# A change to a kernel

A Trainium2 kernel in Tile for eight cores. Each change is traced through the code before it is run; then its result is given, and at the end why.

## The inputs

From the reference program:

~~~python
D_MODEL = 1024
BATCH = 1
SEQ = 2048
DEPTH = 2
CHUNK = 64
PLE_DIM = 256
N_A = DEPTH // 2
N_B = DEPTH - N_A
POOL_WINDOWS = (2, 4, 8, 16)
N_POOL_GROUPS = len(POOL_WINDOWS)
POOL_GROUP_DIM = D_MODEL // N_POOL_GROUPS
POOL_WMAX = max(POOL_WINDOWS)
SB_HEADS = 16
SB_HEAD_DIM = D_MODEL // SB_HEADS
SB_SCALE = SB_HEAD_DIM ** -0.5
Q_BLOCK = 128
EPS = 1e-6
kernel_name = "yoco_pool_stickbreaking_hybrid"
_drawn_inputs = setup_float32
def setup_float32(seed: int = 0) -> dict:
    key = jax.random.key(0)
    ks = jax.random.split(key, 20)
    D, C = D_MODEL, POOL_GROUP_DIM
    f32 = jnp.float32
    def nrm(k, shape, fan_in, gain=1.0):
        return jax.random.normal(k, shape, f32) * (gain * fan_in ** -0.5)
    def gain(k, shape):
        return 1.0 + 0.05 * jax.random.normal(k, shape, f32)
    return {
        "x": jax.random.normal(ks[0], (BATCH, SEQ, D), f32),
        "p": jax.random.normal(ks[1], (DEPTH, BATCH, SEQ, PLE_DIM), f32),
        "a_norm": gain(ks[2], (N_A, D)),
        "a_w_in": nrm(ks[3], (N_A, D, 2 * D), D),
        "a_w_group": nrm(ks[4], (N_A, N_POOL_GROUPS, C, C), C),
        "a_scale": gain(ks[5], (N_A, D)),
        "a_w_out": nrm(ks[6], (N_A, D, D), D, 0.5),
        "kv_norm": gain(ks[7], (D,)),
        "w_kv": nrm(ks[8], (D, 2 * D), D),
        "k_norm": gain(ks[9], (SB_HEAD_DIM,)),
        "b_norm": gain(ks[10], (N_B, D)),
        "b_w_in": nrm(ks[11], (N_B, D, 2 * D), D),
        "b_q_norm": gain(ks[12], (N_B, SB_HEAD_DIM)),
        "b_w_out": nrm(ks[13], (N_B, D, D), D, 0.5),
        "ple_w": nrm(ks[14], (DEPTH, PLE_DIM, D), PLE_DIM, 0.5),
        "ple_gate_w": nrm(ks[15], (DEPTH, D, D), D),
    }
def setup_float32(seed=0):
    import zlib
    import numpy as np
    out = dict(_drawn_inputs(seed))
    spreads = {}
    factors = {'a_norm': 3.169,
     'a_scale': 4.426,
     'kv_norm': 6.002,
     'k_norm': 8.0,
     'b_norm': 5.954,
     'b_q_norm': 8.0}
    for name, (base, spread) in spreads.items():
        noise = np.random.default_rng([zlib.crc32(name.encode()), seed]).standard_normal(out[name].shape)
        drawn = base * np.exp(spread * noise) if base else spread * noise
        out[name] = __import__('jax').numpy.asarray(drawn.astype(out[name].dtype))
    for name, factor in factors.items():
        out[name] = (out[name] * factor).astype(out[name].dtype)
    return out
def setup_inputs():
    return {k: jnp.asarray(v).astype(jnp.bfloat16) for k, v in setup_float32(0).items()}
~~~

## The kernel

This version passes the check below.

~~~python
import numpy as np
import ml_dtypes
import concourse.bass as bass
import concourse.tile as tile
from concourse import mybir
from contextlib import ExitStack
F32 = mybir.dt.float32
BF16 = mybir.dt.bfloat16
F16 = mybir.dt.float16
I32 = mybir.dt.int32
ACT = mybir.ActivationFunctionType
ALU = mybir.AluOpType
AX = mybir.AxisListType
PSUM = bass.MemoryType.PSUM
D = 1024
KT = 8
EPS = 1e-6
NC = 8
GROUPS = [list(range(8))]
WINDOWS = (2, 4, 8, 16)
def input_shard_spec() -> dict[str, tuple]:
    return {}
SEG = 64
ORD = (0, 4, 1, 5, 2, 6, 3, 7)
def _band_tables():
    t = np.arange(128)[None, :]
    s = np.arange(128)[:, None]
    k = np.arange(16)[:, None]
    th = np.arange(16)[None, :]
    def one(first, segs):
        size = 128 // segs
        main = np.zeros((128, 4, 128), np.float32)
        halo = np.zeros((32, 4, segs, 16), np.float32)
        out = np.zeros((128, 640), np.float32)
        for g, w in enumerate(WINDOWS):
            cnt = np.minimum(t + 1, w) if first else np.full_like(t, w)
            main[:, g] = np.where((s <= t) & (s > t - w) & (s // size == t // size), 1.0 / cnt, 0.0) - (s == t)
            if not first:
                for x in range(segs):
                    lo = 16 * (x + 2 - segs)
                    halo[lo:lo + 16, g, x] = np.where(k - 16 > th - w, 1.0 / w, 0.0)
        out[:, 0:512] = main.reshape(128, 512)
        out[:32, 512:512 + 64 * segs] = halo.reshape(32, 64 * segs)
        return out
    return np.concatenate([one(c == 0, 1) for c in range(NC)] + [one(False, 2)], axis=0)
def _const_table():
    ident = np.eye(128, dtype=np.float32)
    flip = ident[::-1].copy()
    swap = np.roll(ident, SEG, axis=0)
    flip64 = flip @ swap
    p = np.arange(128)[:, None]
    c = np.arange(128)[None, :]
    mask = np.where(c <= p, -1e30, 0.0)
    step = np.where(p == c + 1, 1.0, 0.0) - ident
    ones = np.where(p == 0, 1.0, 0.0) + 0.0 * c
    edge = np.where((p == 0) & (c == 127), 1.0, 0.0)
    bf = np.concatenate([mask, swap @ mask, ident], axis=1).astype(ml_dtypes.bfloat16).view(np.uint16)
    hf = np.concatenate([ident, flip, flip64, swap, step, ones, edge, swap @ step, swap @ ones, swap @ edge],
                        axis=1).astype(np.float16).view(np.uint16)
    return np.concatenate([bf, hf], axis=1).view(ml_dtypes.bfloat16)
def kernel(tc: tile.TileContext, ins: dict, outs: list) -> None:
    nc = tc.nc
    out = outs[0]
    bands_d = nc.inline_tensor(_band_tables().astype(np.float16), name="bands")
    const_d = nc.inline_tensor(_const_table(), name="consts")
    pid = nc.sync.partition_id()
    outer, stage_a = ExitStack(), ExitStack()
    def pool(es, name, bufs, **kw):
        return es.enter_context(tc.tile_pool(name=name, bufs=bufs, **kw))
    cp = pool(outer, "const", 1)
    kp = pool(outer, "keep", 1)
    sp = pool(outer, "small", 2)
    b1p = pool(outer, "b1", 2)
    bk = pool(outer, "b1keep", 1)
    psB = pool(outer, "psB", 2, space=PSUM)
    wa = pool(stage_a, "wA", 1)
    aa = pool(stage_a, "actA", 1)
    psA = pool(stage_a, "psA", 3, space=PSUM)
    consts = cp.tile([128, 13 * 128], BF16, name="consts_sb")
    nc.scalar.dma_start(out=consts[:, 256:512], in_=const_d[:, 256:512])
    ident = consts[:, 256:384]
    masks = [consts[:, 128 * n:128 * n + 128] for n in range(2)]
    (ident16, flip16, flip64, swap16, step16, ones16, edge16, step16s, ones16s, edge16s) = [
        consts[:, 128 * n:128 * n + 128].bitcast(F16) for n in range(3, 13)]
    band_sb = [cp.tile([128, 640], F16, name=f"band{h}") for h in range(2)]
    grow = cp.tile([32, 128], BF16, name="grow")
    hrow = cp.tile([2, 128], BF16, name="hrow")
    for n, src in enumerate([ins["a_norm"][0, :], ins["a_scale"][0, :], ins["b_norm"][0, :], ins["kv_norm"][:]]):
        nc.scalar.dma_start(out=grow[8 * n:8 * n + 8, :], in_=src.rearrange("(kt p) -> kt p", p=128))
    x_sb = [aa.tile([128, D], BF16, name=f"x{h}") for h in range(2)]
    xh_sb = [aa.tile([128, D], BF16, name=f"xo{h}", tag=f"sg{h}") for h in range(2)]
    warm = cp.tile([128, 1], F32, name="warm")
    nc.vector.memset(warm[:], 0.0)
    nc.scalar.activation(warm[:], warm[:], ACT.Sigmoid)
    for h in range(2):
        for q in range(1, 4):
            nc.gpsimd.memset(xh_sb[h][32 * q:32 * q + 32, :], 0.0)
    def rows(dst, src, h):
        if h == 0:
            nc.sync.dma_start(out=dst[:, :], in_=src[bass.ds(pid * 128, 128), :])
        else:
            for x in range(2):
                nc.sync.dma_start(out=dst[64 * x:64 * x + 64, :], in_=src[bass.ds(pid * 64 + 1024 + 512 * x, 64), :])
    def load_x(h):
        rows(x_sb[h], ins["x"][0], h)
        if h == 0:
            prev = (pid + 15) % 16
            nc.sync.dma_start(out=xh_sb[h][0:32, :], in_=ins["x"][0, bass.ds(prev * 128 + 96, 32), :])
        else:
            for x in range(2):
                nc.sync.dma_start(out=xh_sb[h][16 * x:16 * x + 16, :],
                                  in_=ins["x"][0, bass.ds(pid * 64 + 1008 + 512 * x, 16), :])
    def load_w(p_, src, cols, name, splits=1, after=None):
        w = p_.tile([128, src.shape[0] // 128, cols], BF16, tag=name, name=name)
        v = src.rearrange("(kt p) n -> p kt n", p=128)
        step = cols // splits
        for s in range(splits):
            ld = nc.sync.dma_start(out=w[:, :, s * step:(s + 1) * step], in_=v[:, :, s * step:(s + 1) * step])
            if after is not None:
                tc.add_manual_dep(ld.ins, after.ins.name,
                                  mybir.DependencyInfo(mybir.DependencyClass.Sync, mybir.DependencyReason.DATA),
                                  reason="load behind the exchange")
        return w
    load_x(0)
    nc.sync.dma_start(out=band_sb[0][:], in_=bands_d[bass.ds(pid * 128, 128), :])
    w_in = wa.tile([128, KT, 2048], BF16, name="w_in")
    w_in_v = ins["a_w_in"][0].rearrange("(kt p) n -> p kt n", p=128)
    for s in range(4):
        nc.sync.dma_start(out=w_in[:, :, s * 512:(s + 1) * 512], in_=w_in_v[:, :, s * 512:(s + 1) * 512])
        if s == 0:
            load_x(1)
            nc.sync.dma_start(out=band_sb[1][:], in_=bands_d[1024:1152, :])
    w_grp = wa.tile([128, 4, 2, 256], BF16, name="w_grp")
    nc.sync.dma_start(out=w_grp[:], in_=ins["a_w_group"][0].rearrange("g (ct p) d -> p g ct d", p=128))
    w_out = load_w(wa, ins["a_w_out"][0], D, "w_out", 2)
    nc.sync.dma_start(out=consts[:, 512:], in_=const_d[:, 512:])
    nc.sync.dma_start(out=consts[:, 0:256], in_=const_d[:, 0:256])
    p_sb = []
    for h in range(2):
        pt = aa.tile([128, 256], BF16, name=f"p0{h}")
        rows(pt, ins["p"][0, 0], h)
        p_sb.append(pt)
    for n, src in enumerate([ins["k_norm"].rearrange("(o h p) -> o h p", o=1, h=1),
                             ins["b_q_norm"].rearrange("o (h p) -> o h p", h=1)]):
        nc.sync.dma_start(out=hrow[n:n + 1, :].rearrange("o (h p) -> o h p", h=2), in_=src.to_broadcast([1, 2, 64]))
    ple0 = load_w(wa, ins["ple_w"][0], D, "ple0")
    gate0 = load_w(wa, ins["ple_gate_w"][0], D, "gate0", 2)
    w4r = bk.tile([128, KT, 512], BF16, name="w4r", tag="kv")
    w4 = kp.tile([128, KT, 512], F16, name="w4")
    for n, (src, off) in enumerate([
        (ins["b_w_in"][0], 0), (ins["w_kv"], 0), (ins["w_kv"], 1024), (ins["b_w_in"][0], 1024),
    ]):
        v = src.rearrange("(kt p) n -> p kt n", p=128)
        nc.sync.dma_start(out=w4r[:, :, n * 128:(n + 1) * 128], in_=v[:, :, bass.ds(pid * 128 + off, 128)])
    ple1 = load_w(kp, ins["ple_w"][1], D, "ple1")
    p1_sb = []
    for h in range(2):
        pt = kp.tile([128, 256], BF16, name=f"p1{h}")
        rows(pt, ins["p"][1, 0], h)
        p1_sb.append(pt)
    zeros = cp.tile([128, 1], F32, name="zeros")
    nc.gpsimd.memset(zeros[:], 0.0)
    gps0 = psA.tile([128, 1024], BF16, tag="d0", name="gT")
    nc.tensor.transpose(gps0[:, 0:32], grow[:], ident[0:32, 0:32])
    gains = cp.tile([128, 32], F32, name="gains")
    nc.vector.tensor_copy(gains[:], gps0[:, 0:32])
    a_norm, a_scale = gains[:, 0:8], gains[:, 8:16]
    def rsqrt(ss, n, inv, tag):
        v = sp.tile([128, n], F32, name="rs_v", tag=f"{tag}v")
        nc.vector.tensor_scalar(v[:], ss, inv, EPS, op0=ALU.mult, op1=ALU.add)
        y = sp.tile([128, n], I32, name="rs_y", tag=f"{tag}y")
        nc.vector.tensor_scalar(y[:], v[:].bitcast(I32), -0.5, float(0x5F3759DF), op0=ALU.mult, op1=ALU.add)
        yf = y[:].bitcast(F32)
        t = sp.tile([128, n], F32, name="rs_t", tag=f"{tag}t")
        for _ in range(2):
            nc.vector.scalar_tensor_tensor(t[:], yf, -0.5, v[:], op0=ALU.mult, op1=ALU.mult)
            nc.vector.tensor_tensor(t[:], t[:], yf, op=ALU.mult)
            nc.vector.scalar_tensor_tensor(yf, t[:], 1.5, yf, op0=ALU.add, op1=ALU.mult)
        return yf
    def transposes(src, perm, dst_ps, n=KT):
        for kt in range(n):
            nc.tensor.transpose(dst_ps[:, kt * 128:(kt + 1) * 128], src[:, kt * 128:(kt + 1) * 128], perm)
    class Stream:
        def __init__(self, act, ps, sfx):
            self.act, self.ps, self.sfx = act, ps, sfx
            self.n = 0
        def sb(self, shape, dtype, tag, name=None):
            self.n += 1
            return self.act.tile(shape, dtype, tag=f"{tag}{self.sfx}", name=f"{name or tag}{self.sfx}_{self.n}")
        def d(self, dtype=F32):
            self.n += 1
            return self.ps.tile([128, 512 if dtype == F32 else 1024], dtype, tag=f"d{self.sfx}",
                                name=f"d{self.sfx}_{self.n}")
    def gate_stage(S, xa, pt, ple, gate, res, ev=None, add=None):
        xab = S.sb([128, D], BF16, "xab")
        nc.scalar.copy(xab[:], xa[:])
        tps = S.d(BF16)
        transposes(xab, ident, tps)
        xaT = S.sb([128, KT, 128], BF16, "pooT")
        if ev is None:
            nc.vector.tensor_copy(xaT[:].rearrange("p a b -> p (a b)"), tps[:])
        else:
            nc.scalar.copy(xaT[:].rearrange("p a b -> p (a b)"), tps[:])
        pps = S.d(BF16)
        transposes(pt, ident, pps, 2)
        pT = S.sb([128, 2, 128], BF16, "pT")
        nc.scalar.copy(pT[:].rearrange("p a b -> p (a b)"), pps[:, 0:256])
        for n in range(2):
            sl = slice(n * 512, (n + 1) * 512)
            gps = S.d()
            for kt in range(KT):
                nc.tensor.matmul(gps[:], lhsT=xaT[:, kt, :], rhs=gate[:, kt, sl], start=kt == 0, stop=kt == KT - 1)
            sg = S.sb([128, 512], F32, "sg")
            nc.scalar.activation(sg[:], gps[:], ACT.Sigmoid)
            lps = S.d()
            for kt in range(2):
                nc.tensor.matmul(lps[:], lhsT=pT[:, kt, :], rhs=ple[:, kt, sl], start=kt == 0, stop=kt == 1)
            nc.vector.tensor_tensor(sg[:], lps[:], sg[:], op=ALU.mult)
            (add or nc.vector).tensor_tensor(res[:, sl], xa[:, sl], sg[:], op=ALU.add)
    def phase_a(h, S):
        stat = cp.tile([128, 2], F32, name=f"statA{h}")
        nc.vector.memset(stat[:], 1.0)
        junk = S.sb([128, D], BF16, "xab")
        junk2 = S.sb([128, D], BF16, "hn")
        nc.vector.tensor_tensor_reduce(junk[:], x_sb[h][:], x_sb[h][:], 1.0, 0.0, ALU.mult, ALU.add, stat[:, 0:1])
        nc.scalar.activation(junk2[0:32, :], xh_sb[h][0:32, :], ACT.Square, accum_out=stat[0:32, 1:2])
        rA = rsqrt(stat[:], 2, 1.0 / D, f"rA{h}")
        segs = 1 + h
        hw = 640 + 64 * segs
        bs = S.sb([128, 768], F16, "xs")
        nc.vector.tensor_scalar(bs[:, 0:512], band_sb[h][:, 0:512], rA[:, 0:1], None, op0=ALU.mult)
        nc.vector.tensor_scalar(bs[:, 640:hw], band_sb[h][:, 512:hw - 128], rA[:, 1:2], None, op0=ALU.mult)
        nc.vector.tensor_scalar(bs[:, 512:640], ident16, rA[:, 0:1], None, op0=ALU.mult)
        hpT = S.sb([128, KT, 512], F16, "hpT")
        for kt in range(KT):
            ps = S.d()
            nc.tensor.matmul(ps[:], lhsT=x_sb[h][:, kt * 128:(kt + 1) * 128], rhs=bs[:, 0:512],
                             start=True, stop=False, skip_group_check=True)
            nc.tensor.matmul(ps[:].rearrange("p (g t) -> p g t", g=4 * segs)[:, :, 0:16],
                             lhsT=xh_sb[h][:, kt * 128:(kt + 1) * 128],
                             rhs=bs[:, 640:hw].rearrange("p (g t) -> p g t", g=4 * segs),
                             start=False, stop=True, skip_group_check=True)
            if kt % 2:
                nc.scalar.activation(hpT[:, kt, :], ps[:], ACT.Copy, scale=a_norm[:, kt:kt + 1])
            else:
                nc.vector.tensor_scalar(hpT[:, kt, :], ps[:], a_norm[:, kt:kt + 1], None, op0=ALU.mult)
        hT = S.sb([128, KT, 128], F16, "hT")
        for q in range(2):
            tps = S.d()
            for kt in range(4 * q, 4 * q + 4):
                nc.tensor.matmul(tps[:, (kt % 4) * 128:(kt % 4) * 128 + 128], lhsT=x_sb[h][:, kt * 128:(kt + 1) * 128],
                                 rhs=bs[:, 512:640], start=True, stop=True)
            nc.vector.tensor_tensor(hT[:, 4 * q:4 * q + 4, :], tps[:].rearrange("p (a b) -> p a b", a=4),
                                    a_norm[:, 4 * q:4 * q + 4].unsqueeze(2).to_broadcast([128, 4, 128]), op=ALU.mult)
        pooT = S.sb([128, KT, 128], F16, "pooT")
        for half in range(2):
            ps = S.d()
            for c in range(4):
                ct = half * 4 + c
                for kt in range(KT):
                    nc.tensor.matmul(ps[:, c * 128:(c + 1) * 128], lhsT=w_in[:, kt, ct * 128:(ct + 1) * 128],
                                     rhs=hpT[:, kt, (ct // 2) * 128:(ct // 2 + 1) * 128],
                                     start=kt == 0, stop=kt == KT - 1)
            nc.scalar.copy(pooT[:, half * 4:half * 4 + 4, :].rearrange("p a b -> p (a b)"), ps[:])
        zs = S.sb([128, KT, 128], F16, "zs")
        for half in range(2):
            ps = S.d()
            for c in range(4):
                ct = half * 4 + c
                for kt in range(KT):
                    nc.tensor.matmul(ps[:, c * 128:(c + 1) * 128],
                                     lhsT=w_in[:, kt, 1024 + ct * 128:1024 + (ct + 1) * 128],
                                     rhs=hT[:, kt, :], start=kt == 0, stop=kt == KT - 1)
            zsl = zs[:, half * 4:half * 4 + 4, :]
            nc.scalar.activation(zsl.rearrange("p a b -> p (a b)"), ps[:], ACT.Sigmoid)
            for c in range(4):
                ct = half * 4 + c
                nc.vector.scalar_tensor_tensor(zs[:, ct, :], ps[:, c * 128:(c + 1) * 128],
                                               a_scale[:, ct:ct + 1], zs[:, ct, :], op0=ALU.mult, op1=ALU.mult)
        yT = S.sb([128, KT, 128], F16, "hT")
        for half in range(2):
            ps = S.d()
            for c in range(4):
                dt_ = half * 4 + c
                g, dd = dt_ // 2, dt_ % 2
                for ct in range(2):
                    nc.tensor.matmul(ps[:, c * 128:(c + 1) * 128], lhsT=w_grp[:, g, ct, dd * 128:(dd + 1) * 128],
                                     rhs=pooT[:, 2 * g + ct, :], start=ct == 0, stop=ct == 1)
            nc.vector.tensor_tensor(yT[:, half * 4:half * 4 + 4, :].rearrange("p a b -> p (a b)"), ps[:],
                                    zs[:, half * 4:half * 4 + 4, :].rearrange("p a b -> p (a b)"), op=ALU.mult)
        xa = S.sb([128, D], F32, "xa")
        for n in range(2):
            ps = S.d()
            for kt in range(KT):
                nc.tensor.matmul(ps[:], lhsT=yT[:, kt, :], rhs=w_out[:, kt, n * 512:(n + 1) * 512],
                                 start=kt == 0, stop=kt == KT - 1)
            nc.vector.tensor_tensor(xa[:, n * 512:(n + 1) * 512], ps[:], x_sb[h][:, n * 512:(n + 1) * 512], op=ALU.add)
        x1 = kp.tile([128, D], F32, name=f"x1{h}")
        gate_stage(S, xa, p_sb[h], ple0, gate0, x1)
        return x1
    def phase_a_tail(h, S, x1):
        st = sp.tile([128, 1], F32, name=f"st{h}", tag=f"st{h}")
        junk = S.sb([128, D], BF16, "xab")
        nc.scalar.activation(junk[:], x1[:], ACT.Square, accum_out=st[:])
        r1 = rsqrt(st[:], 1, 1.0 / D, f"r1{h}")
        xn = S.sb([128, D], F16, "hn")
        nc.vector.tensor_scalar(xn[:], x1[:], r1[:, 0:1], None, op0=ALU.mult)
        tps = S.d(F16)
        transposes(xn, flip16, tps)
        xs = kp.tile([128, D], F16, name=f"xs{h}")
        nc.scalar.copy(xs[:], tps[:])
        return xs
    def exchange(dst, src, pattern, kind):
        with tc.collective(replica_groups=GROUPS, shared_outs=[dst], sems=1) as cc:
            (recv,) = cc.sems
            inc = cc.remote_dma_broadcast_einops(dst, src, remote_sem=recv, **{kind: pattern})
            cc.wait_inc(recv, inc, acquire=[dst], expected_ns=6500)
    for n in range(4):
        for kt in range(KT):
            gi = 16 if n in (0, 3) else 24
            nc.gpsimd.tensor_scalar(w4[:, kt, n * 128:(n + 1) * 128], w4r[:, kt, n * 128:(n + 1) * 128],
                                    gains[:, gi + kt:gi + kt + 1], 1.0, op0=ALU.mult, op1=ALU.mult)
    kvz = bk.tile([128, 3, 16, 128], F16, name="kv", tag="kv")
    kT, vv, zz = kvz[:, 0], kvz[:, 1], kvz[:, 2]
    qp = bk.tile([128, 16, 2, 128], F16, name="qp")
    qkn = [bk.tile([128, 2, 3, 128], F16, name=f"qkn{n}") for n in range(2)]
    for n in range(2):
        nc.gpsimd.memset(qkn[n][:], 0.0)
    xall = [kp.tile([128, 8, D], F16, name="xall0", tag="xall0"), None]
    x1s = [None, None]
    def rsqrt_ops(eng, ss, n, inv, tag):
        v = sp.tile([128, n], F32, name="rs_v", tag=f"{tag}v")
        y = sp.tile([128, n], I32, name="rs_y", tag=f"{tag}y")
        t = sp.tile([128, n], F32, name="rs_t", tag=f"{tag}t")
        yf = y[:].bitcast(F32)
        ops = [
            lambda: eng.tensor_scalar(v[:], ss, inv, EPS, op0=ALU.mult, op1=ALU.add),
            lambda: eng.tensor_scalar(y[:], v[:].bitcast(I32), -0.5, float(0x5F3759DF), op0=ALU.mult, op1=ALU.add),
        ]
        if eng is nc.gpsimd:
            ops.append(lambda: eng.tensor_scalar(v[:], v[:], -0.5, None, op0=ALU.mult))
        for _ in range(2):
            if eng is nc.gpsimd:
                ops += [
                    lambda: eng.tensor_tensor(t[:], yf, yf, op=ALU.mult),
                    lambda: eng.tensor_tensor(t[:], t[:], v[:], op=ALU.mult),
                    lambda: eng.tensor_scalar(t[:], t[:], 1.5, None, op0=ALU.add),
                    lambda: eng.tensor_tensor(yf, t[:], yf, op=ALU.mult),
                ]
            else:
                ops += [
                    lambda: eng.scalar_tensor_tensor(t[:], yf, -0.5, v[:], op0=ALU.mult, op1=ALU.mult),
                    lambda: eng.tensor_tensor(t[:], t[:], yf, op=ALU.mult),
                    lambda: eng.scalar_tensor_tensor(yf, t[:], 1.5, yf, op0=ALU.add, op1=ALU.mult),
                ]
        return ops, yf
    class B1:
        def __init__(self, g):
            self.g = g
            self.raw = b1p.tile([128, 2, 256], F32, name=f"raw{g}", tag="raw")
            self.sq = b1p.tile([128, 2, 256], F32, name=f"sq{g}", tag="sq", bufs=1)
            self.ps, self.sgz = [None, None], [None, None]
        def mm(self, a, part):
            i = 2 * self.g + a
            if part == 0:
                self.ps[a] = psB.tile([128, 512], F32, tag="d", name=f"b{self.g}{a}")
            for kt in range(4 * part, 4 * part + 4):
                if i < 8:
                    lhsT = xall[0][:, i, kt * 128:(kt + 1) * 128]
                else:
                    lhsT = self.rows[a][:, kt * 128:(kt + 1) * 128]
                self.last = nc.tensor.matmul(self.ps[a][:], lhsT=lhsT,
                                             rhs=w4[:, kt, :], start=kt == 0, stop=kt == KT - 1)
        def pack(self, a):
            i = 2 * self.g + a
            r, c = 2 * (i % 4), 64 if i < 12 else 0
            self.rows = getattr(self, "rows", {})
            self.rows[a] = pa.tile([128, D], F16, name=f"rows{i}", tag="rows", bufs=2)
            nc.gpsimd.tensor_copy(self.rows[a][:].rearrange("p (k r c) -> p k r c", k=KT, r=2),
                                  xall[1][:, r:r + 2, :].rearrange("p r (k c) -> p k r c", k=KT)[:, :, :, c:c + 64])
        def evac(self, a, eng):
            ps, slot = self.ps[a], 15 - 2 * self.g - a
            nc.scalar.copy(self.raw[:, a, :], ps[:, 0:256])
            if eng is nc.vector:
                nc.scalar.activation(self.sq[:, a, :], ps[:, 0:256], ACT.Square)
            nc.scalar.copy(kvz[:, 1:3, slot, :], ps[:, 256:512].rearrange("p (b c) -> p b c", b=2))
            self.sgz[a] = b1p.tile([128, 128], F32, name=f"sgz{self.g}{a}", tag="sgz")
            nc.scalar.activation(self.sgz[a][:], ps[:, 384:512], ACT.Sigmoid)
        def spread(self, a, eng):
            slot, raw = 15 - 2 * self.g - a, self.raw[:, a, :]
            if eng is not nc.vector:
                eng.tensor_tensor(self.sq[:, a, :], raw, raw, op=ALU.mult)
            (nc.gpsimd if self.g > 2 else eng).tensor_tensor(zz[:, slot, :], zz[:, slot, :], self.sgz[a][:], op=ALU.mult)
        def chain(self, eng):
            ssum = sp.tile([128, 8], F32, name=f"ssum{self.g}", tag="ssum")
            ops, rr = rsqrt_ops(eng, ssum[:], 8, 1.0 / 64, "rq")
            self.rr = rr.rearrange("p (a g) -> p a g", a=2)
            return [lambda: nc.vector.tensor_reduce(ssum[:], self.sq[:].rearrange("p a (g d) -> p (a g) d", d=64),
                                                    axis=AX.X, op=ALU.add)] + ops
        def norm(self, eng):
            qk = qkn[self.g % 2]
            for a in range(2):
                flat = qk[:, a].rearrange("p b c -> p (b c)")
                eng.tensor_tensor(
                    flat.rearrange("p (g d) -> p g d", d=64)[:, 0:4:3, :],
                    self.raw[:, a, 0:128].rearrange("p (g d) -> p g d", d=64),
                    self.rr[:, a, 0:2].unsqueeze(2).to_broadcast([128, 2, 64]), op=ALU.mult)
                eng.tensor_tensor(
                    qk[:, a, 2, :].rearrange("p (g d) -> p g d", d=64),
                    self.raw[:, a, 128:256].rearrange("p (g d) -> p g d", d=64),
                    self.rr[:, a, 2:4].unsqueeze(2).to_broadcast([128, 2, 64]), op=ALU.mult)
        def transpose(self):
            self.tps = psB.tile([128, 1024], F16, tag="d", name=f"bt{self.g}")
            for a in range(2):
                for w in range(3):
                    nc.tensor.transpose(self.tps[:, (a * 4 + w) * 128:(a * 4 + w + 1) * 128],
                                        qkn[self.g % 2][:, a, w, :], swap16 if w == 2 and self.g > 3 else ident16)
        def diff(self):
            self.dps = psT.tile([128, 512], F32, tag="t", name=f"dv{self.g}")
            for a in range(2):
                slot, o = 15 - 2 * self.g - a, self.dps[:, (1 - a) * 128:(2 - a) * 128]
                nc.tensor.matmul(o, lhsT=step16 if slot > 7 else step16s, rhs=vv[:, slot, :], start=a == 0, stop=slot == 15,
                                 skip_group_check=True)
                if slot < 15:
                    nc.tensor.matmul(o, lhsT=edge16 if slot > 6 else edge16s, rhs=vv[:, slot + 1, :], start=False, stop=True,
                                     skip_group_check=True)
        def keep_diff(self):
            lo = 14 - 2 * self.g
            nc.scalar.copy(dv[:, lo:lo + 2, :].rearrange("p a b -> p (a b)"), self.dps[:, 0:256])
        def place(self):
            t4 = self.tps[:].rearrange("p (a w t) -> p a w t", a=2, w=4)
            for a in range(2):
                slot = 15 - 2 * self.g - a
                nc.scalar.copy(qp[:, slot], t4[:, a, 0:2, :])
                self.placed = nc.scalar.activation(kT[:, slot, :], t4[:, a, 2, :], ACT.Copy, scale=gqk[:])
        def project_now(self):
            for a in range(2):
                self.mm(a, 0)
                self.mm(a, 1)
                self.evac(a, nc.vector)
                self.spread(a, nc.vector)
            for op in self.chain(nc.vector):
                op()
            self.norm(nc.vector)
    S0, S1 = Stream(aa, psA, "0"), Stream(aa, psA, "1")
    x1s[0] = phase_a(0, S0)
    xs0 = phase_a_tail(0, S0, x1s[0])
    hps = psB.tile([128, 1024], BF16, tag="d", name="hT_")
    nc.tensor.transpose(hps[:, 0:2], hrow[:], ident[0:2, 0:2])
    hg = cp.tile([128, 2], F32, name="hg")
    nc.vector.tensor_copy(hg[:], hps[:, 0:2])
    gqk = cp.tile([128, 1], F32, name="gqk")
    nc.vector.tensor_tensor(gqk[:], hg[:, 0:1], hg[:, 1:2], op=ALU.mult)
    exchange(xall[0][:], xs0[:], "R p f -> S p R f", "repeat")
    x1s[1] = phase_a(1, S1)
    b1s = [B1(0)]
    b1s[0].project_now()
    with tc.issue_after(b1s[0].last.ins):
        xs1 = phase_a_tail(1, S1, x1s[1])
    stage_a.close()
    rt = dict(reuse_waits="tile")
    bp = pool(outer, "B", 1, **rt)
    pP = pool(outer, "attP", 5, **rt)
    pa = pool(outer, "att", 4, **rt)
    pk = pool(outer, "keeps", 7, **rt)
    fp = pool(outer, "fin", 1, **rt)
    psT = pool(outer, "psT", 2, space=PSUM, **rt)
    psO = pool(outer, "psO", 2, space=PSUM, **rt)
    psL = pool(outer, "psL", 2, space=PSUM, **rt)
    xall[1] = bp.tile([128, 8, D], F16, name="xall1", tag="xall1")
    exchange(xall[1][:], xs1[:], "R p f -> S p R f", "repeat")
    dv = bp.tile([128, 16, 128], F16, name="dv")
    ysends = [bp.tile([128, 8, n], F16, name=f"ys{h}") for h, n in enumerate((128, 64, 64))]
    yrecvs = [bp.tile([128, 8, n], F16, name=f"yr{h}") for h, n in enumerate((128, 64, 64))]
    x1hl = [kp.tile([128, D], BF16, name=f"x1hl{n}", tag=f"xs{n}") for n in range(2)]
    class Final:
        def __init__(self, h):
            self.h = h
            self.pl = fp.tile([128, D], F32, name=f"pl{h}", tag=f"pl{h}")
            self.xb = fp.tile([128, D], F32, name=f"xb{h}", tag="xb")
            self.xab = fp.tile([128, D], BF16, name=f"xab{h}", tag="xab")
            self.xaT = fp.tile([128, KT, 128], BF16, name=f"xaT{h}", tag="xaT")
            self.pT = fp.tile([128, 256], BF16, name=f"pT{h}", tag="pT")
            self.res = [fp.tile([128, 512], BF16, name=f"res{h}{n}", tag=f"res{n}") for n in range(2)]
            self.ps = {}
        def embed(self):
            tps = psT.tile([128, 1024], BF16, tag="t", name="pt")
            transposes(p1_sb[self.h], ident, tps, 2)
            nc.scalar.copy(self.pT[:], tps[:, 0:256])
        def ple(self, n):
            ps = psB.tile([128, 512], F32, tag="d", name=f"ple{self.h}{n}")
            for kt in range(2):
                nc.tensor.matmul(ps[:], lhsT=self.pT[:, kt * 128:(kt + 1) * 128], rhs=ple1[:, kt, n * 512:(n + 1) * 512],
                                 start=kt == 0, stop=kt == 1)
            nc.scalar.copy(self.pl[:, n * 512:(n + 1) * 512], ps[:])
        def mm(self, what, n, k0, k1):
            if k0 == 0:
                self.ps[what, n] = psB.tile([128, 512], F32, tag="d", name=f"{what}{self.h}{n}")
            ps = self.ps[what, n]
            for kt in range(k0, k1):
                if what == "bo":
                    lhsT, rhs = yrecvs[self.h][:, kt, :], b_out
                else:
                    lhsT, rhs = self.xaT[:, kt, :], gate1
                nc.tensor.matmul(ps[:], lhsT=lhsT, rhs=rhs[:, kt, n * 512:(n + 1) * 512],
                                 start=kt == 0, stop=kt == KT - 1)
        def resid(self, n):
            sl = slice(n * 512, (n + 1) * 512)
            nc.vector.tensor_tensor(self.xb[:, sl], self.ps["bo", n][:], x1s[self.h][:, sl], op=ALU.add)
            nc.gpsimd.tensor_copy(self.xab[:, sl], self.xb[:, sl])
        def turn(self, n):
            tps = psT.tile([128, 1024], BF16, tag="t", name="xt")
            transposes(self.xab[:, n * 512:(n + 1) * 512], ident, tps, 4)
            nc.scalar.copy(self.xaT[:, 4 * n:4 * n + 4, :].rearrange("p a b -> p (a b)"), tps[:, 0:512])
        def close(self, n):
            sl = slice(n * 512, (n + 1) * 512)
            eng = nc.gpsimd
            sg = fp.tile([128, 512], F32, name=f"sg{self.h}{n}", tag=f"sg{n}")
            nc.scalar.activation(sg[:], self.ps["gt", n][:], ACT.Sigmoid)
            eng.tensor_tensor(sg[:], self.pl[:, sl], sg[:], op=ALU.mult)
            eng.tensor_tensor(self.res[n][:], self.xb[:, sl], sg[:], op=ALU.add)
        def gather(self):
            h = self.h
            every = kp.tile([128, 2, 8, 512], BF16, name=f"every{h}", tag="xall0")
            ev = [every[:, n] for n in range(2)]
            with tc.collective(replica_groups=GROUPS, shared_outs=[every[:]], sems=2) as cc:
                incs = [cc.remote_dma_broadcast_einops(ev[n], self.res[n][:], remote_sem=cc.sems[n],
                                                       repeat="R p f -> S p R f") for n in range(2)]
                for n in range(2):
                    cc.wait_inc(cc.sems[n], incs[n], acquire=[ev[n]], expected_ns=4000)
            for n in range(2):
                nc.sync.dma_start(out=out[0, h * 1024:(h + 1) * 1024, n * 512:(n + 1) * 512]
                                  .rearrange("(r p) f -> p r f", p=128), in_=ev[n])
    class FinalT:
        def __init__(self, x):
            self.x = x
            self.pl = fp.tile([128, 512], F32, name=f"plT{x}", tag="sg1")
            self.xaT = fp.tile([128, 8, 64], BF16, name=f"xaTT{x}", tag="res0")
            self.sg = fp.tile([128, 512], F32, name=f"sgT{x}", tag="sg0")
            self.resT = fp.tile([128, 8, 64], BF16, name=f"resT{x}", tag="res1")
            self.rs = fp.tile([128, 2, 256], BF16, name=f"rs{x}", tag="rs")
        def group(self, ps, q, lhs, rhs, start, stop):
            c = ORD[q] * 128
            for n, (w, r) in enumerate(zip(lhs, rhs)):
                nc.tensor.matmul(ps[:, q * 64:q * 64 + 64], lhsT=w[:, c:c + 128], rhs=r, start=start and n == 0,
                                 stop=stop and n == len(lhs) - 1, skip_group_check=True)
        def pre_ple(self):
            ps = psB.tile([128, 512], F32, tag="d", name=f"plT{self.x}_")
            lo = 64 * self.x
            for q in range(8):
                self.group(ps, q, [ple1[:, kt, :] for kt in range(2)],
                           [pT1[:, kt * 128 + lo:kt * 128 + lo + 64] for kt in range(2)], q == 0, True)
            nc.scalar.copy(self.pl[:], ps[:])
        def pre_x(self):
            self.xps = psB.tile([128, 512], F32, tag="d", name=f"xps{self.x}")
            sel = ident[:, 64 * self.x:64 * self.x + 64]
            for q in range(8):
                self.group(self.xps, q, [w[:] for w in x1hl], [sel, sel], q == 0, False)
        def bout(self, q0, q1):
            yr = yrecvs[1 + self.x]
            for q in range(q0, q1):
                self.group(self.xps, q, [b_out[:, kt, :] for kt in range(KT)], [yr[:, kt, :] for kt in range(KT)],
                           False, True)
        def xT(self, half, copy):
            copy(self.xaT[:, 4 * half:4 * half + 4, :].rearrange("p a b -> p (a b)"),
                 self.xps[:, 256 * half:256 * half + 256])
        def gt(self, q0, q1, k0, k1):
            if q0 == 0 and k0 == 0:
                self.gps = psB.tile([128, 512], F32, tag="d", name=f"gps{self.x}")
            for q in range(q0, q1):
                self.group(self.gps, q, [gate1[:, ORD[k], :] for k in range(k0, k1)],
                           [self.xaT[:, k, :] for k in range(k0, k1)], q == 0 and k0 == 0, k1 == KT)
        def sig(self, half):
            sl = slice(256 * half, 256 * half + 256)
            nc.scalar.activation(self.sg[:, sl], self.gps[:, sl], ACT.Sigmoid)
        def close(self, half, eng):
            sl = slice(256 * half, 256 * half + 256)
            eng.tensor_tensor(self.sg[:, sl], self.pl[:, sl], self.sg[:, sl], op=ALU.mult)
            nc.vector.tensor_tensor(self.resT[:, 4 * half:4 * half + 4, :].rearrange("p a b -> p (a b)"),
                                    self.xps[:, sl], self.sg[:, sl], op=ALU.add)
        def outT(self, half):
            tps = psT.tile([128, 1024], BF16, tag="t", name="ot")
            for m in range(2):
                q = 4 * half + 2 * m
                nc.tensor.transpose(tps[:, m * 128:m * 128 + 128],
                                    self.resT[:, q:q + 2, :].rearrange("p a b -> p (a b)"), ident)
            nc.scalar.copy(self.rs[:, half, :], tps[:, 0:256])
        def gather(self):
            base = 1024 + 512 * self.x
            every = kp.tile([128, 2, 8, 256], BF16, name=f"everyT{self.x}", tag="xall0")
            with tc.collective(replica_groups=GROUPS, shared_outs=[every[:]], sems=2) as cc:
                incs = [cc.remote_dma_broadcast_einops(every[:, n], self.rs[:, n, :], remote_sem=cc.sems[n],
                                                       repeat="R p f -> S p R f") for n in range(2)]
                for n in range(2):
                    cc.wait_inc(cc.sems[n], incs[n], acquire=[every[:, n]], expected_ns=2500)
            for n in range(2):
                for nh in range(2):
                    c = nh * 512 + n * 256
                    (nc.sync, (nc.sync, nc.scalar)[self.x])[nh].dma_start(
                        out=out[0, base:base + 512, c:c + 256].rearrange("(r p) f -> p r f", p=64),
                        in_=every[64 * nh:64 * nh + 64, n])
    def split(n, most):
        k = -(-n // most)
        return [n // k + (1 if x < n % k else 0) for x in range(k)]
    class Tile16:
        def __init__(self, i):
            self.i, self.slot, self.nblk = i, 15 - i, i + 1
            self.P, self.ops = [None, None], None
            self.aT = {}
        def logits(self, hd, b0, nb):
            if b0 == 0:
                self.P[hd] = pP.tile([128, 2048], F16, name=f"P{self.i}{hd}", tag="P")
            w, sl = nb * 128, self.slot + b0
            l = psL.tile([128, 512], F32, tag="l", name="l")
            nc.tensor.matmul(l[:, 0:w], lhsT=qp[:, self.slot, hd, :],
                             rhs=kT[:, sl:sl + nb, :].rearrange("p a b -> p (a b)"),
                             start=True, stop=b0 > 0, skip_group_check=True)
            if b0 == 0:
                nc.tensor.matmul(l[:, 0:128], lhsT=ident, rhs=masks[self.i // 8], start=False, stop=True, skip_group_check=True)
            keep = pk.tile([128, 512], F32, tag="keep", name="keep")
            nc.scalar.activation(keep[:, 0:w], l[:, 0:w], ACT.Sigmoid, scale=-0.125)
            return keep
        def scan(self, hd, b0, nb, l):
            w, p0, P = nb * 128, b0 * 128, self.P[hd]
            nc.vector.tensor_tensor_scan(P[:, p0:p0 + w], l[:, 0:w], zeros[:].to_broadcast([128, w]),
                                         1.0 if b0 == 0 else P[:, p0 - 1:p0], op0=ALU.mult, op1=ALU.add)
        def flip(self, hd, done, n):
            tps = psT.tile([128, 1024], F16, tag="t", name="t")
            P, c0 = self.P[hd], done * 128
            for b in range(n):
                nc.tensor.transpose(tps[:, b * 128:(b + 1) * 128], P[:, c0 + b * 128:c0 + (b + 1) * 128], ident16)
            aT = pa.tile([128, 1024], F16, name=f"aT{self.i}{hd}{done}", tag="aT")
            nc.scalar.copy(aT[:, 0:n * 128], tps[:, 0:n * 128])
            self.aT[hd, done] = aT
        def pv(self, hd, done, n):
            if self.ops is None:
                self.ops = psO.tile([128, 128], F32, tag="o", name=f"o{self.i}")[:]
                nc.tensor.matmul(self.ops, lhsT=ones16 if self.i < 8 else ones16s, rhs=vv[:, self.slot, :], start=True, stop=False,
                                 skip_group_check=True)
            aT = self.aT[hd, done]
            for b in range(n):
                nc.tensor.matmul(self.ops[:, hd * 64:hd * 64 + 64], lhsT=aT[:, b * 128:(b + 1) * 128],
                                 rhs=dv[:, self.slot + done + b, hd * 64:hd * 64 + 64],
                                 start=False, stop=done + b == self.nblk - 1, skip_group_check=True)
        def gate(self):
            self.yrow = pa.tile([128, 128], F16, name=f"yrow{self.i}", tag="yrow")
            nc.vector.tensor_tensor(self.yrow[:], self.ops, zz[:, self.slot, :], op=ALU.mult)
        def turn(self):
            self.ty = psT.tile([128, 1024], F16, tag="t", name="ty")
            nc.tensor.transpose(self.ty[:, 0:128], self.yrow[:], flip16 if self.i < 8 else flip64)
        def send(self):
            if self.i < 8:
                nc.scalar.copy(ysends[0][:, self.i, :], self.ty[:, 0:128])
            else:
                r = 2 * (self.i % 4)
                nc.scalar.copy(ysends[self.i // 4 - 1][:, r:r + 2, :].rearrange("p a b -> p (a b)"), self.ty[:, 0:128])
    pieces, start_of = [], {}
    for i in range(16):
        start_of[i] = len(pieces)
        tile_i, parts, done, b0 = Tile16(i), split(i + 1, 4), 0, 0
        for x, nb in enumerate(parts):
            b0 += nb
            end = (done, b0 - done) if x % 2 or x == len(parts) - 1 or i == 15 else None
            for hd in range(2):
                pieces.append((tile_i, hd, b0 - nb, nb, end))
            done = b0 if end else done
    N = len(pieces)
    at = {}
    def later(k, fn, *args):
        at.setdefault(k, []).append((fn, args))
    def place_b1(g, steps, chain0, per, t_step):
        box, eng = [], nc.vector if g < 5 else nc.gpsimd
        def start():
            box.append(B1(g))
            b1s.append(box[0])
        def quarter(x):
            box[0].mm(x // 2, x % 2)
        early = steps[0] - (5 if g > 3 else 0)
        later(early, start)
        if g > 3:
            later(early, lambda: box[0].pack(0))
            later(early + 2, lambda: box[0].pack(1))
        for x, k in enumerate(steps):
            later(k, quarter, x)
            if x % 2:
                later(k + 1, lambda a: box[0].evac(a, eng), x // 2)
                later(k + 2, lambda a: box[0].spread(a, eng), x // 2)
        ops = []
        def chain_step(first):
            if first:
                ops.extend(box[0].chain(eng))
            for _ in range(per if eng is nc.vector else 9):
                if ops:
                    ops.pop(0)()
        k = chain0
        for x in range(0, 9, per if eng is nc.vector else 5):
            later(k, chain_step, x == 0)
            k += 1
        later(k, lambda: box[0].norm(nc.gpsimd))
        later(t_step, lambda: box[0].transpose())
        later(t_step, lambda: box[0].diff())
        later(t_step + 1, lambda: box[0].place())
        later(t_step, lambda: box[0].keep_diff())
    for g in range(1, 3):
        b1s.append(B1(g))
        b1s[g].project_now()
        b1s[g - 1].transpose()
        b1s[g - 1].place()
        b1s[g - 1].diff()
        b1s[g - 1].keep_diff()
    b_out = load_w(bp, ins["b_w_out"][0], D, "b_out", after=b1s[1].placed)
    gate1 = load_w(bp, ins["ple_gate_w"][1], D, "gate1", after=b1s[1].placed)
    later(3, lambda: b1s[2].transpose())
    later(3, lambda: b1s[2].diff())
    later(4, lambda: b1s[2].place())
    later(3, lambda: b1s[2].keep_diff())
    place_b1(3, [0, 1, 2, 4], 6, 3, 11)
    place_b1(4, [5, 6, 7, 8], 11, 2, 18)
    place_b1(5, [10, 12, 14, 16], 20, 1, 28)
    place_b1(6, [20, 22, 24, 26], 31, 1, 38)
    place_b1(7, [30, 33, 36, 39], 45, 1, 54)
    def split_x1():
        nc.gpsimd.tensor_copy(x1hl[0][:], x1s[1][:])
        nc.gpsimd.tensor_tensor(x1hl[1][:], x1s[1][:], x1hl[0][:], op=ALU.subtract)
    def embed():
        tps = psT.tile([128, 1024], BF16, tag="t", name="pt")
        transposes(p1_sb[1], ident, tps, 2)
        nc.scalar.copy(pT1[:], tps[:, 0:256])
    def turn_y(x):
        exchange(yrecvs[x][:], ysends[x][:], "R p S f -> S p R f", "rearrange")
    pT1 = bp.tile([128, 256], BF16, name="pT1")
    later(3, split_x1)
    later(38, embed)
    later(start_of[8] + 9, turn_y, 0)
    later(start_of[12] + 11, turn_y, 1)
    later(N + 5, turn_y, 2)
    fin0 = Final(0)
    k = 40
    for fn in [lambda: fin0.embed(), lambda: fin0.ple(0), lambda: fin0.ple(1)]:
        later(k, fn)
        k += 1
    for n in range(2):
        for q in range(4):
            later(k, fin0.mm, "bo", n, 2 * q, 2 * q + 2)
            k += 1
        later(k + 1, fin0.resid, n)
    for n in range(2):
        later(k + 2, fin0.turn, n)
        k += 1
    for n in range(2):
        for q in range(4):
            later(k + 1, fin0.mm, "gt", n, 2 * q, 2 * q + 2)
            k += 1
        later(k + 1, fin0.close, n)
    later(k + 3, fin0.gather)
    f = FinalT(0)
    k += 2
    later(k, f.pre_ple)
    later(k + 1, f.pre_x)
    for x in range(4):
        later(k + 2 + x, f.bout, 2 * x, 2 * x + 2)
    later(k + 4, f.xT, 0, nc.scalar.copy)
    later(k + 6, f.xT, 1, nc.scalar.copy)
    for x in range(4):
        later(k + 7 + x, f.gt, 2 * x, 2 * x + 2, 0, 8)
    later(k + 12, f.sig, 0)
    later(k + 13, f.sig, 1)
    later(k + 14, f.close, 0, nc.vector)
    later(k + 15, f.close, 1, nc.vector)
    later(k + 16, f.outT, 0)
    later(k + 17, f.outT, 1)
    later(k + 17, f.gather)
    last = FinalT(1)
    k = N + 5
    later(k, last.pre_ple)
    later(k, last.pre_x)
    later(k, last.bout, 0, 8)
    later(k, last.xT, 0, nc.scalar.copy)
    later(k, last.xT, 1, nc.vector.tensor_copy)
    later(k, last.gt, 0, 8, 0, 4)
    later(k, last.gt, 0, 4, 4, 8)
    later(k, last.sig, 0)
    later(k, last.close, 0, nc.vector)
    later(k, last.gt, 4, 8, 4, 8)
    later(k, last.sig, 1)
    later(k, last.outT, 0)
    later(k, last.close, 1, nc.vector)
    later(k, last.outT, 1)
    later(k, last.gather)
    with tc.manual_schedule(engines={mybir.EngineType.PE, mybir.EngineType.Activation, mybir.EngineType.DVE,
                                     mybir.EngineType.Pool}):
        ls = {}
        ahead = 0
        for k in range(-2, N + 12):
            while ahead < min(N, k + 3 + min(4, max(0, k // 8))):
                t, hd, b0, nb, _ = pieces[ahead]
                ls[ahead] = t.logits(hd, b0, nb)
                ahead += 1
            if 0 <= k < N:
                t, hd, b0, nb, end = pieces[k]
                t.scan(hd, b0, nb, ls.pop(k))
                if end is not None:
                    later(k + 1, t.flip, hd, *end)
                    later(k + 3, t.pv, hd, *end)
                    if hd == 1 and sum(end) == t.nblk:
                        g = k + (5, 7, 9, 9 if t.i < 14 else (7 if t.i < 15 else 4))[t.i // 4]
                        later(g, t.gate)
                        later(g + 1, t.turn)
                        later(g + 1, t.send)
            for fn, args in at.pop(k, []):
                fn(*args)
        assert not at, at
    outer.close()
~~~

## The check

Each version is built for the chip and then run in the instruction-level simulator with its race detector on. The run must end, and the outputs must be finite and agree with the reference within bounds. A version can fail by a data race, a semaphore race, a deadlock, NaN or inf, wrong values, a read of memory that it has not written, or a refusal by the build. The simulator fills memory that was never written with NaN and refuses most reads of bytes that still belong to an earlier tile. Tile gives a tile its slot at its first write; tiles of one tag take their slots in the order in which the code first writes them, while other ready work may be reordered; a deadlock over slots is found when the kernel is built.

## Change 1, to the kernel above

~~~diff
--- before.py
+++ after.py
@@ -718,7 +718,7 @@
     place_b1(4, [5, 6, 7, 8], 11, 2, 18)
     place_b1(5, [10, 12, 14, 16], 20, 1, 28)
     place_b1(6, [20, 22, 24, 26], 31, 1, 38)
-    place_b1(7, [30, 33, 36, 39], 45, 1, 54)
+    place_b1(7, [29, 31, 33, 35], 44, 1, 54)
     def split_x1():
         nc.gpsimd.tensor_copy(x1hl[0][:], x1s[1][:])
         nc.gpsimd.tensor_tensor(x1hl[1][:], x1s[1][:], x1hl[0][:], op=ALU.subtract)
@@ -730,12 +730,12 @@
         exchange(yrecvs[x][:], ysends[x][:], "R p S f -> S p R f", "rearrange")
     pT1 = bp.tile([128, 256], BF16, name="pT1")
     later(3, split_x1)
-    later(38, embed)
-    later(start_of[8] + 9, turn_y, 0)
-    later(start_of[12] + 11, turn_y, 1)
+    later(33, embed)
+    later(start_of[8] + 6, turn_y, 0)
+    later(start_of[12] + 6, turn_y, 1)
     later(N + 5, turn_y, 2)
     fin0 = Final(0)
-    k = 40
+    k = 36
     for fn in [lambda: fin0.embed(), lambda: fin0.ple(0), lambda: fin0.ple(1)]:
         later(k, fn)
         k += 1
@@ -743,15 +743,15 @@
         for q in range(4):
             later(k, fin0.mm, "bo", n, 2 * q, 2 * q + 2)
             k += 1
-        later(k + 1, fin0.resid, n)
+        later(k + 2, fin0.resid, n)
     for n in range(2):
-        later(k + 2, fin0.turn, n)
+        later(k + 3, fin0.turn, n)
         k += 1
     for n in range(2):
         for q in range(4):
-            later(k + 1, fin0.mm, "gt", n, 2 * q, 2 * q + 2)
+            later(k + 2, fin0.mm, "gt", n, 2 * q, 2 * q + 2)
             k += 1
-        later(k + 1, fin0.close, n)
+        later(k + 2, fin0.close, n)
     later(k + 3, fin0.gather)
     f = FinalT(0)
     k += 2
@@ -803,7 +803,7 @@
                     later(k + 1, t.flip, hd, *end)
                     later(k + 3, t.pv, hd, *end)
                     if hd == 1 and sum(end) == t.nblk:
-                        g = k + (5, 7, 9, 9 if t.i < 14 else (7 if t.i < 15 else 4))[t.i // 4]
+                        g = k + {7: 5, 11: 5, 14: 6, 15: 4}.get(t.i, (5, 7, 9, 9)[t.i // 4])
                         later(g, t.gate)
                         later(g + 1, t.turn)
                         later(g + 1, t.send)
~~~

### Trace

**Step 1. Hunks in order.**
- `place_b1(7, ...)`: matmul steps 30,33,36,39 become 29,31,33,35, and the chain start goes from 45 to 44. Touches psB tag `d`, `rows`, `raw`, `sq`, `sgz`, `qkn[1]`.
- `embed` 38→33 (psT, `pT1`). `turn_y` 0 moves from `start_of[8]+9` to `+6`, and `turn_y` 1 from `start_of[12]+11` to `+6` (`ysends`, `yrecvs`, collectives).
- `fin0` starts at k=36 instead of 40. `resid`, `turn`, `gt` and `close` get one more step of delay. Touches psB, psT and the `fp` tags; all of `f` shifts with k.
- The gate delay becomes a dict: tile 7 goes 7→5, tile 11 goes 9→5, tile 14 goes 7→6, tile 15 stays 4, the others are unchanged.

**Step 2. Piece numbers.** `split(i + 1, 4)` gives 1, 2, 3 and 4 parts for the four quarters of the tiles, with two heads each. `start_of` is therefore 0,2,4,6; 8,12,16,20; 24,30,36,42; 48,56,64,72, and N=80. The last pieces are 23 for tile 7, 47 for tile 11, 71 for tile 14 and 79 for tile 15.

**Step 3. Is every `ysends` slice written before its exchange is traced?** An exchange traced too early would read unwritten bytes.
- Tile 7: gate 28, `turn` and `send` 29. `turn_y(0)` is at 24+6=30. Tile 6 ends at 19, gates at 26 and sends at 27.
- Tile 11: gate 52, send 53. `turn_y(1)` is at 48+6=54. Tile 10 ends at 41 and sends at 51.
- Tile 14: gate 77, send 78. Tile 15: gate 83, send 84. `turn_y(2)` is at 85.

All sends precede their exchange, the first two by exactly one step.

**Step 4. Does a gate now come before its last `pv`?** `later(k + 3, t.pv, ...)` puts tile 7's last `pv` at 26 against gate 28, tile 11's at 50 against 52, and tile 14's at 74 against 77. For tile 15 it is 82 against 83. The psO slots (two) are only released earlier: tile 9's first `pv` at 35 finds tile 7 gated at 28, and tile 13's at 61 finds tile 11 gated at 52. `zz` for tiles 14 and 15 comes from group 7's `spread` at 33 and 37. No early read.

**Step 5. Group 7's `rows`, two slots.** `early` = 29−5 = 24, so `pack(0)` is at 24 and `pack(1)` at 26. rows14 takes the slot of rows12, last read by group 6's second quarter at 22. rows15 takes the slot of rows13, last read by group 6's fourth quarter at 26, the same step. Which comes first in `at[26]`? `place_b1(6)` registers its quarter before `place_b1(7)` registers its pack, so the read is traced first, and Pool waits on PE in the forward direction only. No cycle.

**Step 6. `sq` has `bufs=1`.** Group 7 runs with `eng` = gpsimd, so its first `sq` write is in `spread(0)`. Quarter 1 is at 31, evac at 32, spread at 33. Group 6's `sq` is read by the `tensor_reduce` in `chain`, first popped at 31. So 31 precedes 33: a thin margin, but ordered. `raw` (two slots) for group 7 is first written at 32 and displaces group 5's, last read by its `norm` at 22. `sgz70` at 32 displaces sgz60, spread at 24.

**Step 7. Does the chain finish before `norm`?** On Pool there is one reduce plus 2+1+8 ops, twelve in all. `range(0, 9, 5)` has two trips of nine pops, at 44 and 45, and `norm` is at 46. `qkn[1]` was last read by group 5's transposes at 28. Transpose is at 54 and `place` at 55. Logits for piece 64 are emitted at k=58, because `ahead < k+3+4`. Complete in time.

**Step 8. psB, two slots under a fixed engine order.** A cycle would need an allocation whose release comes later in the order.
- ps61 is freed at 27; bt5 28→29; ps70 29→evac 32; ps71 33→evac 36.
- ple0 at 37, freed in the same call.
- At 38, registration order gives bt6 and then ple1. bt6 takes ps71's slot, ple1 the one ple0 freed by its copy.
- At 39, `place` of group 6 is registered before `fin0.mm`, so bt6 is released before bo0 begins.
- bo0 39→resid 45; bo1 43→resid 49. Both slots are full from 43 to 45, and no other psB tile starts in that window.
- gt0 51→close 55, beside bt7 54→place 55.

At 55, can gt1 get a slot? The order there is `place`, `close(0)`, then the gt1 matmul: `place_b1(7)` is registered first, and `close` is registered at the end of the first gt loop, before the second loop. Both releases precede gt1, which lives until 59.

**Step 9. `f` against `fin0`.** After the gt loops k=57, `close(1)` is at 59, gather at 60 and `f` starts at k=59. `pre_ple` now shares step 59 with `close(1)`, and both use tag `sg1`. Could `plT0` be written ahead of `sg01`, reversing the slot order? `FinalT(0)` calls `fp.tile` earlier, but a slot is given at first write. `close(1)` was appended to `at[59]` before `f.pre_ple`, so `sg01` is written and read first, and the copy into `plT0` follows. It also frees gt1's bank before `pre_ple`. Then xps 60→74, gps 66→72. Settled by the registration order.

**Step 10. Remaining `fin0` reads.** `xab` is written at 45 and 49, and `turn` comes at 50 and 51. gt0 reads `xaT` blocks 0–3 at 51 and 52, and blocks 4–7 from 53, after `turn(1)` at 51. `bo` at 39 reads `yrecvs[0]`, traced at 30; `bout` at 61 reads `yrecvs[1]`, traced at 54. `res00`'s slot is reused by `f.xaT` at 63, after the gather at 60; `res01`'s slot goes to `resT` at 73.

**Step 11. psT and `embed`.** Each psT tile is evacuated in the call that fills it or in the next entry of the same step (`turn`/`send`, `diff`/`keep_diff`). Moving `embed` to 33 adds no held slot. `pT1` is first read at 59.

**Step 12. Collectives.** The order stays turn_y 0 (30), turn_y 1 (54), gather (60), gather (76), turn_y 2 (85), last gather (85). Semaphores come from each `tc.collective`; how the builder assigns them is not printed. Every core runs the same order, and each send depends only on work traced earlier. `every0` reuses `xall0`, whose last reader is group 3's matmul at step 4.

**Step 13. Bookkeeping.** All keys lie between 0 and 85, the loop ends at 91, so `assert not at` holds. No new operand, shape or tile size appears.

**Step 14. Weighing.** Nothing found fails. The riskiest new access is the `plT0` write in the step of `close(1)`, closed by `later(k + 2, fin0.close, n)` being registered before `later(k, f.pre_ple)`; next comes bt6 beside ple1 at 38, closed by ple0's copy and by `place` heading step 39. The forecast is a pass.

Verdict before the run: it passes the check (chance of passing: 91 in 100).

### Result

The version passed the check.

## Why change 1 passed

A near version deadlocked:

~~~text
concourse.bass_interp.DeadlockException: Deadlock detected!
Tile ple01_2113 (needed by I-2114, InstMatmult from kernel.py::493) is waiting for a slot of tag 'd' of pool 'psB' (bufs=2); all of that tag's slots are held by b71_2059, bt6_2100.
If the tiles on a line above must be live at the same time, raise bufs= for their tag or give some of them another tag.
Core 0, ins I-2115, InstMatmult from kernel.py::493 deadlocked waiting for instruction I-2114, InstMatmult from kernel.py::493 to start in instruction I-2115
Core 0, ins I-2116, InstTensorCopy from kernel.py::495 deadlocked waiting for instruction I-2115, InstMatmult from kernel.py::493 to complete in instruction I-2116
[cut]
~~~

From that version to this one:

~~~diff
--- before.py
+++ after.py
@@ -719,5 +719,5 @@
     place_b1(5, [10, 12, 14, 16], 20, 1, 28)
     place_b1(6, [20, 22, 24, 26], 31, 1, 38)
-    place_b1(7, [30, 33, 36, 39], 45, 1, 54)
+    place_b1(7, [29, 31, 33, 35], 44, 1, 54)
     def split_x1():
         nc.gpsimd.tensor_copy(x1hl[0][:], x1s[1][:])
~~~

The tightest place is tag `d` of `psB`, with two slots, at step 38. There `place_b1(6, ...)` allocates `bt6`, which is freed only by its copies in `place` at 39. Later in the same step `fin0.ple(1)` allocates `ple01`. If `b71` has begun by then, its last matmul and its evacuation must therefore come before `ple01` as well.

`place_b1(7, [29, 31, 33, 35], 44, 1, 54)` does this: `b71` starts at 33, ends at 35 and is evacuated at 36. `ple00` is filled and copied at 37. At 38 the two slots serve `bt6` and `ple01`.

The near version kept `[30, 33, 36, 39]`, so `b71` starts at 36 and is evacuated at 40. At 38 both slots are held, as the message says: "all of that tag's slots are held by b71_2059, bt6_2100". Under `tc.manual_schedule` PE stops at the `ple01` matmul, with `b71`'s last quarter (39) behind it. Activation stops at the copy of `ple01`, with `place` (39) behind it. Neither holder can be released.

The old step list also stands in the kernel before the change. There `k = 40` put `ple(0)` and `ple(1)` at 41 and 42, after `place` at 39 and the evacuation at 40.

The rule comes from the message and the code: with engine order fixed, neither an allocation nor an instruction that waits on it may stand, on any queue, ahead of the work that releases its slot.

On a chip. No chip run of this version is shown, and a pass in the simulator leaves that open.

The trace in hindsight. The forecast was right. Step 8 decided it, listing "ps71 33→evac 36" before bt6 and ple1 at 38; these recount correctly, as do the bo, gt and f steps.

Step 7 is false in one place: "On Pool there is one reduce". `chain` issues `nc.vector.tensor_reduce`, so the reduce runs on DVE and eleven ops run on Pool. The total of twelve and the end at 45 stand.

Step 12 rested on the builder's semaphore assignment, which is not printed; the pass settles that for the checker only.

To carry over. When work is moved earlier under a manual schedule, list for each shared PSUM tag the step of every tile's first write and of its evacuation, and check at each new allocation that a slot is released earlier in the order of the waiting engines.
